# A change to a kernel

A Trainium2 kernel in raw Bass. Each change is traced through the code before it is run; then its result is given, and at the end why.

## The inputs

From the reference program:

~~~python
D_MODEL = 1024
BATCH = 1
SEQ = 256
DEPTH = 2
POOL_WINDOWS = (2, 4, 8, 16)
N_POOL_GROUPS = 4
POOL_GROUP_DIM = 64
POOL_WIDTH = N_POOL_GROUPS * POOL_GROUP_DIM
DIFF_HEADS = 6
DIFF_HEAD_DIM = 64
DIFF_V_DIM = 2 * DIFF_HEAD_DIM
DIFF_QK = 2 * DIFF_HEADS * DIFF_HEAD_DIM
DIFF_WIDTH = DIFF_HEADS * DIFF_V_DIM
DIFF_QBLOCK = 128
CONV_CH = 256
CONV_WIDTH = 31
MOBA_HEADS = 6
MOBA_HEAD_DIM = 128
MOBA_WIDTH = MOBA_HEADS * MOBA_HEAD_DIM
MOBA_BLOCK = 256
MOBA_TOPK = 3
MOBA_QCHUNK = 16
MIX_WIDTH = POOL_WIDTH + DIFF_WIDTH
AB_IN = POOL_WIDTH + 2 * DIFF_QK + DIFF_WIDTH
CD_IN = 2 * CONV_CH + 3 * MOBA_WIDTH
D_FF = -(-8 * D_MODEL // (3 * 256)) * 256
N_AB = (DEPTH + 1) // 2
N_CD = DEPTH // 2
EPS = 1e-6
NEG = -1e30
kernel_name = "hybrid_pool_diffattn_conformer_moba_trunk"
_drawn_inputs = setup_inputs
def setup_inputs(seed: int = 0) -> dict:
    key = jax.random.key(seed)
    ks = jax.random.split(key, 20)
    f32 = jnp.float32
    def nrm(k, shape, s):
        return jax.random.normal(k, shape, f32) * s
    return {
        "x": nrm(ks[0], (BATCH, SEQ, D_MODEL), 1.0),
        "norm_mix_g": 1.0 + nrm(ks[1], (DEPTH, D_MODEL), 0.02),
        "norm_ffn_g": 1.0 + nrm(ks[2], (DEPTH, D_MODEL), 0.02),
        "norm_final_g": 1.0 + nrm(ks[3], (D_MODEL,), 0.02),
        "ab_w_in": nrm(ks[4], (N_AB, D_MODEL, AB_IN), D_MODEL ** -0.5),
        "ab_w_out": nrm(ks[5], (N_AB, MIX_WIDTH, D_MODEL), MIX_WIDTH ** -0.5),
        "pool_w": nrm(ks[6], (N_AB, N_POOL_GROUPS, POOL_GROUP_DIM, POOL_GROUP_DIM), POOL_GROUP_DIM ** -0.5),
        "pool_scale": 1.0 + nrm(ks[7], (N_AB, POOL_WIDTH), 0.02),
        "diff_lambda": nrm(ks[8], (N_AB, 4, DIFF_HEAD_DIM), 0.1),
        "diff_subln_g": 1.0 + nrm(ks[9], (N_AB, DIFF_V_DIM), 0.02),
        "cd_w_in": nrm(ks[10], (N_CD, D_MODEL, CD_IN), D_MODEL ** -0.5),
        "cd_w_out": nrm(ks[11], (N_CD, MIX_WIDTH, D_MODEL), MIX_WIDTH ** -0.5),
        "conv_w": nrm(ks[12], (N_CD, CONV_WIDTH, CONV_CH), CONV_WIDTH ** -0.5),
        "conv_b": nrm(ks[13], (N_CD, CONV_CH), 0.02),
        "conv_ln_g": 1.0 + nrm(ks[14], (N_CD, CONV_CH), 0.02),
        "conv_ln_b": nrm(ks[15], (N_CD, CONV_CH), 0.02),
        "ffn_w_gate": nrm(ks[16], (DEPTH, D_MODEL, D_FF), D_MODEL ** -0.5),
        "ffn_w_up": nrm(ks[17], (DEPTH, D_MODEL, D_FF), D_MODEL ** -0.5),
        "ffn_w_down": nrm(ks[18], (DEPTH, D_FF, D_MODEL), D_FF ** -0.5),
    }
def setup_inputs(seed=0):
    import zlib
    import numpy as np
    out = dict(_drawn_inputs(seed))
    spreads = {}
    factors = {'norm_ffn_g': 3.253,
     'norm_final_g': 3.013,
     'pool_scale': 7.182,
     'diff_subln_g': 3.933,
     'conv_b': 5.781,
     'conv_ln_g': 8.0,
     'conv_ln_b': 8.0}
    for name, (base, spread) in spreads.items():
        noise = np.random.default_rng([zlib.crc32(name.encode()), seed]).standard_normal(out[name].shape)
        drawn = base * np.exp(spread * noise) if base else spread * noise
        out[name] = __import__('jax').numpy.asarray(drawn.astype(out[name].dtype))
    for name, factor in factors.items():
        out[name] = (out[name] * factor).astype(out[name].dtype)
    return out
~~~

## The kernel

This version passes the check below. Parts that the changes do not touch are left out, as marked.

~~~python
import math
from contextlib import ExitStack
import concourse.bass as bass
from concourse import mybir
F32 = mybir.dt.float32
F32R = mybir.dt.float32r
BF16 = mybir.dt.bfloat16
ALU = mybir.AluOpType
ACT = mybir.ActivationFunctionType
AX_X = mybir.AxisListType.X
P = 128
HALVES = 2
EPS = 1e-6
NEG = -1e30
POOL_WINDOWS = (2, 4, 8, 16)
LAM_INIT = 0.8 - 0.6 * math.exp(-0.3 * 0)
IDENT_MADE = 3
MASK_MADE = IDENT_MADE + 3
CONSTS_MADE = MASK_MADE + 1 + sum(1 + (w - 1) for w in POOL_WINDOWS)
CONV_SWISHED = 5
SLAB = 2048
PARTED = 4
FIRST_SLABS = 2
FIRST_PARTS = 3
RAW_SLOTS = 3
SLOTS = 6
LOADS = 2
OUT_ROWS = ((2, 0, 4, 6), (2, 4, 6, 0))
NAT = (4, 5)
# ... lines 30 to 43 stand in the diff
        counts[r] += 16 if FIRST_SLABS <= n < PARTED else 16 * LOADS
        loads.append((key, r, free[r]))
        return r, counts[r]
    def prepare(key, r, made):
        place[key] = len(preps)
        preps.append((r, made))
        free[r] = [("lo", len(preps))]
    def slab(key):
        r = ring.pop(0)
        ring.append(r)
        prepare(key, *load(key, r))
    for l in range(2):
# ... lines 56 to 61 stand in the diff
        for i in range(NCH):
            if i in SEVEN_AT[l]:
                x, y, z = ring
                if i == SEVEN_AT[l][0]:
                    free[SPARE] = (free[SPARE] or []) + [("forms", l + 1)]
                b11 = load(("block", l, i, 0), x)
                b12 = load(("block", l, i + 1, 0), y)
                b22 = load(("block", l, i + 1, 1), z)
                down = load(("down", l, i - 1), SPARE)
                prepare(("b11", l, i), *b11)
                prepare(("t1", l, i), x, None)
                prepare(("t3", l, i), y, None)
                prepare(("t2", l, i), x, None)
                b21 = load(("block", l, i, 1), y)
                place["raw", l, i] = (b11, b12, b22, b21)
                prepare(("down", l, i - 1), *down)
                prepare(("b22", l, i), *b22)
                prepare(("b21", l, i), *b21)
                free[y].append(("sum", 4 * units + 4))
                prepare(("t4", l, i), x, None)
                prepare(("down", l, i + 1), *load(("down", l, i + 1), SPARE))
                ring[:] = [z, y, x]
# ... lines 84 to 91 left out
        place["end", l] = len(preps)
    return loads, preps, place
# ... lines 94 to 102 left out
def trunk(nc, x, x_cols, norm_mix_g, norm_ffn_g, norm_final_g, params_in, slabs, out):
    SEQ, D = x.shape
    KC = D // P
# ... lines 106 to 112 left out
    HALFD = D // 2
    assert SEQ == 2 * P and D == 1024 and DFF == NCH * 256 and POOL == 256 and CONV == 256
    loads, preps, place = places()
# ... lines 116 to 118 left out
    SLABS = len(preps)
    assert slabs.shape[0] == len(loads) and params_in.shape[1] == 4 * P + 2 * (TAPS + 4)
# ... lines 121 to 125 left out
        return place["down", l, i]
    def seven_no(l, i):
        return len(SEVEN_AT[0]) * l + SEVEN_AT[l].index(i)
    def ends_mixed(l, a):
        return l == 0 and a == NCH - 3
    def in_seven(l, i):
        return i in SEVEN_AT[l] or i - 1 in SEVEN_AT[l]
    ctx = ExitStack()
    with ctx:
        def sb(name, shape, dt=F32):
            return ctx.enter_context(nc.sbuf_tensor(name, shape, dt))
        def sem(name):
            return ctx.enter_context(nc.semaphore(name))
        raw = sb("raw", [P, RAW_SLOTS, SLAB])
        w_hi = sb("w_hi", [P, SLOTS, SLAB], F32R)
        w_lo = sb("w_lo", [P, SLOTS, SLAB], F32R)
        xT = sb("xT", [P, KC, 2, HALVES, P], F32R)
# ... lines 143 to 150 stand in the diff
        chan_half = sb("chan_half", [P, 2, 2])
        ident = sb("ident", [P, P])
        ident_b = sb("ident_b", [P, P], BF16)
        mask_b = sb("mask_b", [P, 4, P], BF16)
        sumsq = sb("sumsq", [P, 5])
        rscale = sb("rscale", [P, HALVES])
        power = sb("power", [P, 4])
        meansq = sb("meansq", [P, 4])
        rstd = sb("rstd", [P, 4])
        rmax = sb("rmax", [P, 8])
        nmax = sb("nmax", [P, 8])
        sums = sb("sums", [P, 8])
        coef = sb("coef", [P, 8])
        rsum = sb("rsum", [P, 8])
        osq = sb("osq", [P, 4])
        lam_t = sb("lam_t", [P, 4])
        stats = sb("stats", [P, HALVES, 6])
        mv = sb("mv", [P, HALVES, 2])
# ... lines 169 to 177 left out
            rows = mix_sb("rows", [P, 3, SEQ])
        forms_hi = sb("forms_hi", [P, HALVES, KC, P], F32R)
        forms_lo = sb("forms_lo", [P, HALVES, KC, P], F32R)
        spare = sb("spare", [P, SLAB])
        forms = spare[:, :].rearrange("p (h k t) -> p h k t", h=HALVES, k=KC)
# ... lines 183 to 203 left out
        sum_a, sum_b, sum_c, sum_d = (
            [work[:, 4 * j:4 * j + 4, :].rearrange("p b k -> p (b k)") for j in (1, 2, 0)] + [xn[:, 0:HALFD]])
        seven_out = (sum_c, sum_b, sum_a, sum_d)
        seven_tmp = [xn[:, HALFD + 256 * j:HALFD + 256 * j + 256] for j in range(2)]
# ... lines 208 to 210 left out
        u_odd = xn[:, 0:2 * (UPAD + SEQ)].rearrange("p (b t) -> p b t", b=2)
        dT = u_sb
        ones = probT[:, 0, 0, :]
        qT, kT = qk_sb[:, 0, :, :], qk_sb[:, 1, :, :]
        gained = qk_sb[:, :, :, :].rearrange("p m s t -> p m (s t)")
        ln = xn[:, 0:HALFD].rearrange("p (n t) -> p n t", n=2)
        PAD = TAPS - 1
        conv_in = branch[:, 0:2, 0:PAD + SEQ]
        conv_acc = branch[:, 2:4, 0:SEQ]
        x_loaded = [sem(f"x_loaded{i}") for i in range(HALVES)]
        cols_loaded = [sem(f"cols_loaded{i}") for i in range(4)]
        ones_made = sem("ones_made")
        col0_hi = sem("col0_hi")
        cols_hi = sem("cols_hi")
        cols_lo = sem("cols_lo")
        rows_made = sem("rows_made")
        rows_t = sem("rows_t")
        rows_copied = sem("rows_copied")
# ... lines 229 to 235 stand in the diff
        forms_made = sem("forms_made")
        forms_hi_ready = sem("forms_hi_ready")
        forms_ready = sem("forms_ready")
        seven_copied = sem("seven_copied")
        seven_added = sem("seven_added")
        half_loaded = [sem(f"half_loaded{i}") for i in range(PARTED - FIRST_SLABS)]
        first_loaded = [sem(f"first_loaded{i}") for i in range(FIRST_SLABS * FIRST_PARTS)]
        hi_ready = sem("hi_ready")
        lo_ready = sem("lo_ready")
        slab_used = sem("slab_used")
        part_hi = sem("part_hi")
        part_lo = sem("part_lo")
        consts = sem("consts")
        acc_done = sem("acc_done")
        edge_done = sem("edge_done")
        h_added = sem("h_added")
# ... lines 252 to 289 left out
        branch_dve = sem("branch_dve")
        branch_lo = sem("branch_lo")
        pooled = sem("pooled")
        conv_step = sem("conv_step")
        up_done = sem("up_done")
        silu_done = sem("silu_done")
        act_ready = sem("act_ready")
        act_t = sem("act_t")
        summed = sem("summed")
        at_hi = sem("at_hi")
        at_lo = sem("at_lo")
        dve_chain = sem("dve_chain")
        POWS = ([("norm", 0, 0), ("norm", 0, 1)] + [("head", j, 0) for j in range(3)]
                + [("norm", st, hf) for st in (1, 2) for hf in range(2)]
                + [("ln", 0, 0)] + [("norm", st, hf) for st in (3, 4) for hf in range(2)])
        def pow_no(kind, a, b=0):
            return POWS.index((kind, a, b)) + 1
# ... lines 307 to 313 stand in the diff
        LOW_AT = [[i for i in range(2, NCH - l) if not in_seven(l, i)] for l in range(2)]
        SEVEN_HALF, SEVEN_CHUNK, SEVEN_TURN_BANK = (0, 1, 1, 0), (1, 1, 0, 0), (7, 4, 7, 6)
        LAST_TURN_BANK = (7, 4, 6, 7)
        EDGE = (0, 1)
        LAST_ACT = (2, half_of_acts(1, NCH - 1))
        TURNED = [2 * j + half for j in EDGE for half in range(HALVES)]
        def up_no(l, i):
            return (len(EDGE) + 2) * l + EDGE.index(i) + 1
        def last_up_no(q):
            return len(EDGE) + q + 1
        def turn_no(l, n):
            return len(TURNED) * l + 4 * (len(SEVEN_AT[0]) if l else 0) + TURNED.index(n) + 1
        def seven_turn_no(l, i, j):
            return len(TURNED) * (l + 1) + 4 * seven_no(l, i) + j + 1
        def turn_bank(l, a, j):
            return (LAST_TURN_BANK if ends_mixed(l, a) else SEVEN_TURN_BANK)[j]
        def sum_no(l, n):
            i, q = divmod(n, 2)
            return (2 * (NCH - len(EDGE)) - 4 * len(SEVEN_AT[0])) * l \
                + 2 * (i - len(EDGE) - 2 * sum(a < i for a in SEVEN_AT[l])) + q + 1
        def part_no(s, p=0):
            return FIRST_SLABS * p + s + 1 if s < FIRST_SLABS else FIRST_SLABS * (FIRST_PARTS - 1) + s + 1
        block = ctx.enter_context(nc.Block())
        @block.sync
        def _(sp):
            def load(n):
                key, r, free = loads[n]
                for what, count in free or ():
# ... lines 342 to 350 stand in the diff
                    for s in range(FIRST_SLABS):
                        sp.dma_start(raw[:, s, c], slabs[s, :, c]).then_inc(first_loaded[FIRST_PARTS * s + p], 16)
                    if p == 0:
                        sp.dma_start(x_rest[:, 1, :], cols_of[:, 1, :]).then_inc(cols_loaded[1], 16)
                    if p == 1:
                        sp.dma_start(x_rest[:, 2:4, :], cols_of[:, 2:4, :]).then_inc(cols_loaded[2], 16)
                for s in range(FIRST_SLABS):
# ... lines 358 to 363 stand in the diff
                    sp.wait_ge(normed, norm_no(st))
                sp.dma_start(gain[:, :], g.broadcast_to([P, D])).then_inc(gain_loaded, 16)
            def load_all(l, part):
                for n, (key, r, free) in enumerate(loads):
# ... lines 368 to 374 stand in the diff
                            sp.dma_start(params[:, :], params_in).then_inc(params_loaded, 16)
            def load_x():
                sp.wait_ge(cols_lo, KC)
                for half in range(HALVES):
                    sp.dma_start(h[:, half, :], x[half * P:(half + 1) * P, :]).then_inc(x_loaded[half], 16)
            for l in range(2):
                load_all(l, "mix")
                load_gain(2 * l + 1)
                load_all(l, "out")
                load_all(l, "ffn")
                load_gain(2 * l + 2)
            for b in range(2):
                c = slice(b * HALFD, (b + 1) * HALFD)
                sp.wait_ge((normed, last_scaled)[b], (norm_no(4) + 1, 1)[b])
                sp.dma_start(out[0:P, c], h[:, 0, c]).then_inc(out_stored, 16)
            sp.wait_ge(normed, norm_no(4) + 2)
            sp.dma_start(out[P:2 * P, 3 * D // 4:], h[:, 1, 3 * D // 4:]).then_inc(out_stored, 16)
            sp.wait_ge(normed, norm_no(4) + 3)
            sp.wait_ge(last_scaled, 2)
            sp.dma_start(out[P:2 * P, 0:3 * D // 4], h[:, 1, 0:3 * D // 4]).then_inc(out_stored, 16)
            sp.wait_ge(out_stored, 16 * 2 * HALVES)
        @block.gpsimd
        def _(pool):
# ... lines 398 to 406 left out
            assert made[0] == IDENT_MADE
# ... lines 408 to 413 left out
            for g, w in enumerate(POOL_WINDOWS):
                r = slice(64 * (g % 2), 64 * (g % 2) + 64)
# ... lines 416 to 418 left out
            assert made[0] == CONSTS_MADE
            for n, (kind, a, b) in enumerate(POWS):
# ... lines 421 to 423 left out
                elif kind == "head":
                    o, i, e = osq[:, :], osq[:, :], power[:, :]
                else:
                    o, i, e = rstd[:, 2:4], meansq[:, 2:4], power[:, 0:2]
                nc.gpsimd.tensor_tensor(o, i, e, ALU.pow).then_inc(pow_done, 1)
        @block.scalar
        def _(act):
            A = nc.scalar.activation
            def split_hi(s):
                r, made = preps[s]
                act.wait_ge(raw_loaded[r], made)
                if s >= SLOTS:
                    act.wait_ge(slab_used, s - SLOTS + 1)
                c = slice((FIRST_PARTS * 512 if s < FIRST_SLABS else SLAB // 2) if s < PARTED else 0, SLAB)
                A(w_hi[:, s % SLOTS, c], raw_of(r, c), ACT.Copy).then_inc(hi_ready, 1)
            def split_sum_hi(l, i, name):
                s = place[name, l, i]
                act.wait_ge(block_sum, 4 * seven_no(l, i) + SUMS.index(name) + 1)
                act.wait_ge(slab_used, s - SLOTS + 1)
                A(w_hi[:, s % SLOTS, :], raw_of(preps[s][0]), ACT.Copy).then_inc(hi_ready, 1)
# ... lines 444 to 450 stand in the diff
                        act.wait_ge(cols_loaded[0], 16)
                    act.wait_ge(cols_loaded[min(k, 2 + k // 4)], 16)
                    A(xT_hi[:, :, k, :], x_in[k].rearrange("p (n t) -> p n t", n=HALVES), ACT.Copy,
                      scale=gcol[:, k:k + 1]).then_inc(cols_hi, 1)
            def split_his(*slabs):
                for s in slabs:
                    if s < SLABS:
                        split_hi(s)
            def norm_squares(st, half):
                for b in range(2):
                    if st == 0:
                        if b == 0:
                            act.wait_ge(x_loaded[half], 16)
                    else:
                        act.wait_ge(h_added, 4 * (st - 1) + 2 * half + b + 1)
                    if b == 1 or half == 1 or st > 0:
                        act.wait_ge(squared, 4 * st + 2 * half + b)
                    A(xn[:, b * HALFD:(b + 1) * HALFD], h[:, half, b * HALFD:(b + 1) * HALFD], ACT.Square,
                      accum_out=sumsq[:, 2 * half + b:2 * half + b + 1]).then_inc(squared, 1)
            def norm_hi(st, half, blocks=(0, 1)):
                for b in blocks:
                    act.wait_ge(normed_t, norm_no(st, half, b) + 1)
                    A(xT_hi[:, half, 4 * b:4 * b + 4, :], bank[:, 6 + b, :].rearrange("p (k t) -> p k t", k=4),
                      ACT.Copy).then_inc(xt_hi, 1)
            def q_evac(g, sub=0):
                if g == 0:
                    act.wait_ge(*((q_done, 1) if sub == 0 else (slab_used, mix0[0] + NAT[0] + 2)))
                    A(qT[:, sub, :], bank[:, Q_FIRST[sub], 0:SEQ], ACT.Copy).then_inc((q_half, q_copied)[sub], 1)
                    return
                act.wait_ge(q_done, g + 1)
                A(qT.rearrange("p s t -> p (s t)"), bank[:, QK_BANKS[g][0], :], ACT.Copy).then_inc(q_copied, 1)
# ... lines 482 to 497 left out
            def copy_tile(j, sub):
# ... lines 499 to 504 left out
                A((qT, kT)[sub // 2][:, sub % 2, :], bank[:, QK_PAIR_BANKS[sub % 2], 0:SEQ], ACT.Copy).then_inc(tile_copied, 1)
            def normalize(j):
                act.wait_ge(rsum_ready, j + 1)
                for q, pq in ((0, p0), (1, p1)):
                    for hd in range(2):
                        last = A(pq[:, hd, :], pq[:, hd, :], ACT.Copy, scale=rsum[:, 4 * q + hd:4 * q + hd + 1])
                last.then_inc(probs_ready, 1)
            def probT_evac(l, j):
                g = 3 * l + j
                for hd in range(1 + l):
                    act.wait_ge(prob_t, 2 * g + hd + 1)
                    A(probT[:, hd, :, :].rearrange("p b q -> p (b q)"), bank[:, PROB_T_BANKS[j][hd], 0:3 * P],
                      ACT.Copy).then_inc(probT_a, 1)
# ... lines 518 to 523 left out
            def y_hi_evac(l, j):
                act.wait_ge(y_t, 3 * l + j + 1)
                A(yT_hi[:, :, 2 + 2 * j:4 + 2 * j, :],
                  bank[:, Y_BANK[l][j], :].rearrange("p (h k t) -> p h k t", h=2, k=2), ACT.Copy).then_inc(y_hi, 1)
            def mix0_act():
# ... lines 529 to 532 left out
                for half in range(HALVES):
                    act.wait_ge(pow_done, pow_no("norm", 0, half))
                    act.wait_ge(slab_used, 3)
                    A(v[:, half, 0:512], bank[:, 4 + half, :], ACT.Copy, scale=rstd[:, half:half + 1])\
                        .then_inc(nat_copied, 1)
                for half in range(HALVES):
                    act.wait_ge(slab_used, 4)
                    A(u_sb[:, half, :], bank[:, 6 + half, 0:POOL], ACT.Copy, scale=rstd[:, half:half + 1])
                    A(v[:, half, 512:768], bank[:, 6 + half, 256:512], ACT.Copy, scale=rstd[:, half:half + 1])\
                        .then_inc(nat_copied, 1)
                act.wait_ge(rows_t, 1)
                for i in range(2):
                    last = A(rT[:, i, :], bank[:, R_BANK, 0:SEQ], ACT.Copy)
# ... lines 546 to 549 left out
                A(u_in[:, :, UPAD:], bank[:, 6, :].rearrange("p (c t) -> p c t", c=2), ACT.Copy).then_inc(branch_act, 1)
# ... lines 551 to 567 left out
                for c in range(2):
                    A(yT_hi[:, :, c, :], bank[:, POOL_BANK, c * 256:(c + 1) * 256].rearrange("p (h t) -> p h t", h=2),
                      ACT.Copy, scale=chan[:, c, TAPS + 3:TAPS + 4]).then_inc(branch_act, 1)
# ... lines 571 to 579 left out
            def mix1_act():
# ... lines 581 to 584 left out
                def v_evac(half):
                    act.wait_ge(*((nat_done, 2) if half == 0 else (slab_used, m + 4)))
                    A(v[:, half, 0:512], bank[:, 5, :], ACT.Copy).then_inc(nat_copied, 1)
                def last_v_evac(half):
                    act.wait_ge(*((nat_done, 3) if half == 0 else (slab_used, m + 5)))
                    A(v[:, half, 512:768], bank[:, 4 + half, 0:256], ACT.Copy).then_inc(nat_copied, 1)
# ... lines 591 to 600 left out
                A(conv_in[:, :, PAD:PAD + SEQ], bank[:, 6, :].rearrange("p (c t) -> p c t", c=2), ACT.Copy,
# ... lines 602 to 640 left out
                A(yT_hi[:, :, 0:2, :].rearrange("p h c t -> p c h t"),
                  conv_acc.rearrange("p c (h t) -> p c h t", h=2), ACT.Copy, scale=0.5).then_inc(branch_act, 1)
                split_his(f + 2)
            def last_squares():
                for n, c in enumerate((slice(0, HALFD), slice(HALFD, HALFD + 256))):
                    act.wait_ge(h_added, 15 + n)
                    act.wait_ge(squared, 18 + n)
                    A(xn[:, c], h[:, 1, c], ACT.Square, scale=float(D) ** -0.5, accum_out=sumsq[:, 2 + n:3 + n])\
                        .then_inc(squared, 1)
            def last_scale(half):
                act.wait_ge(pow_done, pow_no("norm", 4, half))
                act.wait_ge(gain_used, 2 + half)
                c = slice(0, HALFD) if half else slice(HALFD, 2 * HALFD)
                A(h[:, half, c], gained[:, 1 - half, :], ACT.Copy, scale=rstd[:, half:half + 1]).then_inc(last_scaled, 1)
            def ffn_act(l):
# ... lines 656 to 662 left out
                def at_hi_evac(n, p, ip, half):
                    act.wait_ge(act_t, turn_no(l, n))
                    A(actT_hi[:, half, 2 * ip:2 * ip + 2, :].rearrange("p k t -> p (k t)"),
                      bank[:, 6 + p, 0:256], ACT.Copy).then_inc(at_hi, 1)
# ... lines 667 to 671 left out
                for b in range(2):
                    act.wait_ge(xt_lo, norm_no(2 * l + 1, 0, b) + 1)
                    A(forms[:, 0, 4 * b:4 * b + 4, :], bank[:, 6 + b, :].rearrange("p (k t) -> p k t", k=4),
                      ACT.Copy).then_inc(x_kept, 1)
# ... lines 676 to 687 left out
                def pair_low(i, q):
# ... lines 689 to 694 left out
                    A(gate_up[:, q, :, :], bank[:, b:b + 2, SEQ:2 * SEQ], ACT.Copy).then_inc(low_copied, 1)
# ... lines 696 to 698 left out
                def act_hi(n, q, ip):
                    act.wait_ge(act_ready, U + n + 1)
                    A(actT_hi[:, :, 2 * ip + q, :], act_sb[:, q, :].rearrange("p (h t) -> p h t", h=HALVES),
                      ACT.Copy).then_inc(at_hi, 1)
# ... lines 703 to 739 left out
                def forms_split():
                    act.wait_ge(forms_made, l + 1)
                    A(forms_hi[:, :, :, :], forms[:, :, :, :], ACT.Copy).then_inc(forms_hi_ready, 1)
                def seven_copy(a):
                    act.wait_ge(slab_used, place["b11", l, a] + 1)
                    act.wait_ge(act_ready, U + 2 * a - 1)
                    A(sum_a, bank[:, 4, :], ACT.Copy).then_inc(seven_copied, 1)
# ... lines 747 to 751 left out
                def seven_hi(a, j):
                    act.wait_ge(act_t, seven_turn_no(l, a, j))
                    half, ip = SEVEN_HALF[j], half_of_acts(l, a + SEVEN_CHUNK[j])
                    A(actT_hi[:, half, 2 * ip:2 * ip + 2, :].rearrange("p k t -> p (k t)"),
                      bank[:, turn_bank(l, a, j), 0:256], ACT.Copy).then_inc(at_hi, 1)
# ... lines 757 to 778 left out
                for i in range(2, NCH - 1):
                    if i + 1 in SEVEN_AT[l]:
                        chunk_before_seven(i, half_of_acts(l, i))
                    elif i + 2 in SEVEN_AT[l]:
# ... lines 783 to 785 left out
                    elif i in SEVEN_AT[l]:
                        seven(i)
                    elif not in_seven(l, i):
# ... lines 789 to 807 left out
                    norm_hi(st, 0)
                    split_his(nxt + 2)
                    norm_squares(st, 1)
                    split_his(nxt + 3)
                else:
                    last_scale(0)
                    last_squares()
                    last_scale(1)
            act.dma_start(first_cols, x_cols[:, 0:KC + SEQ]).then_inc(cols_loaded[0], 16)
            act.wait_ge(consts, 1)
            A(lam_t[:, 0:1], power[:, 0:1], ACT.Copy)
            for p in range(FIRST_PARTS):
                if p:
                    cols_his(p)
                part_his(0, p)
                part_his(1, p)
            cols_his(3)
# ... lines 825 to 832 stand in the diff
            mix1_act()
            ffn_act(1)
        @block.vector
        def _(dve):
            V = nc.vector
            chain = [0]
            def link(ins):
                chain[0] += 1
                ins.then_inc(dve_chain, 1)
                dve.wait_ge(dve_chain, chain[0])
            def split_lo(s):
                dve.wait_ge(hi_ready, s + 1)
                c = slice((FIRST_PARTS * 512 if s < FIRST_SLABS else SLAB // 2) if s < PARTED else 0, SLAB)
                V.tensor_tensor(w_lo[:, s % SLOTS, c], raw_of(preps[s][0], c),
                                w_hi[:, s % SLOTS, c].bitcast(F32), ALU.subtract).then_inc(lo_ready, 1)
            def split_lo_half(s, n):
                dve.wait_ge(hi_ready, s + 1)
                c = slice(n * SLAB // 2, (n + 1) * SLAB // 2)
                part = V.tensor_tensor(w_lo[:, s % SLOTS, c], raw_of(preps[s][0], c),
                                       w_hi[:, s % SLOTS, c].bitcast(F32), ALU.subtract)
                if n:
                    part.then_inc(lo_ready, 1)
# ... lines 855 to 861 stand in the diff
                    if s < SLABS:
                        split_lo(s)
            def cols_los(*ks):
                for k in ks:
                    if k == 0:
                        dve.wait_ge(cols_loaded[0], 16)
                        V.tensor_scalar(xT_hi[:, :, 0, :], x_in[0].rearrange("p (n t) -> p n t", n=HALVES), gcol[:, 0:1],
                                        None, ALU.mult).then_inc(col0_hi, 1)
                        dve.wait_ge(col0_hi, 1)
                    else:
                        dve.wait_ge(cols_hi, k)
                    V.scalar_tensor_tensor(xT_lo[:, :, k, :], x_in[k].rearrange("p (n t) -> p n t", n=HALVES),
                                           gcol[:, k:k + 1], xT_hi[:, :, k, :].bitcast(F32), ALU.mult, ALU.subtract)\
                        .then_inc(cols_lo, 1)
            def norm_rows():
                for half in range(HALVES):
                    n = 2 * half
                    dve.wait_ge(squared, n + 2)
                    link(V.tensor_scalar(meansq[:, half:half + 1], sumsq[:, n:n + 1], D * EPS, None, ALU.add))
                    V.tensor_scalar(meansq[:, half:half + 1], meansq[:, half:half + 1], sumsq[:, n + 1:n + 2],
                                    1.0 / D, ALU.add, ALU.mult).then_inc(pow_asked, 1)
# ... lines 883 to 887 left out
            def norm_add(st, half):
                for b in range(2):
# ... lines 890 to 895 left out
                    if st == 4:
                        dve.wait_ge(gain_loaded, 16 * st)
                        dve.wait_ge(h_added, 4 * (st - 1) + 2 * half + b + 1)
                        V.tensor_tensor(gained[:, b, :], hp, gain[:, b * HALFD:(b + 1) * HALFD],
                                        ALU.mult).then_inc(gain_used, 1)
            def norm_scale(st, half, meanwhile=None):
                n = 4 * st + 2 * half
                dve.wait_ge(squared, n + 1)
                link(V.tensor_scalar(meansq[:, half:half + 1], sumsq[:, 2 * half:2 * half + 1],
                                     D * EPS, None, ALU.add))
                dve.wait_ge(squared, n + 2)
                V.tensor_scalar(meansq[:, half:half + 1], meansq[:, half:half + 1],
                                sumsq[:, 2 * half + 1:2 * half + 2], 1.0 / D, ALU.add, ALU.mult)\
# ... lines 909 to 917 left out
                for b in range(2):
                    c = slice(b * HALFD, (b + 1) * HALFD)
                    V.scalar_tensor_tensor(xn[:, c], h[:, half, c], rstd[:, half:half + 1], gain[:, c],
# ... lines 921 to 924 left out
            def last_columns():
                edge = slice(HALFD + 256, 2 * HALFD)
                dve.wait_ge(h_added, 15)
                dve.wait_ge(normed, norm_no(4) + 1)
                V.tensor_tensor(gained[:, 0, :], h[:, 1, 0:HALFD], gain[:, 0:HALFD], ALU.mult).then_inc(gain_used, 1)
# ... lines 930 to 938 left out
                link(V.scalar_tensor_tensor(xn[:, edge], h[:, 1, edge], 1.0 / D, h[:, 1, edge], ALU.mult, ALU.mult,
# ... lines 940 to 944 left out
                for c in (slice(3 * D // 4, D), slice(HALFD, 3 * D // 4)):
                    V.scalar_tensor_tensor(h[:, 1, c], h[:, 1, c], rstd[:, 1:2], gain[:, c],
                                           ALU.mult, ALU.mult).then_inc(normed, 1)
            def norm_lo(st, half, blocks=(0, 1)):
                for b in blocks:
                    dve.wait_ge(xt_hi, norm_no(st, half, b) + 1)
                    hi, lo = (t[:, half, 4 * b:4 * b + 4, :] for t in (xT_hi, xT_lo))
                    V.tensor_tensor(lo, bank[:, 6 + b, :].rearrange("p (k t) -> p k t", k=4), hi.bitcast(F32),
                                    ALU.subtract).then_inc(xt_lo, 1)
# ... lines 954 to 961 left out
            def maxima(l, j):
# ... lines 963 to 971 left out
                negated(slice(0, maps), 0).then_inc(nmax_ready, 1)
# ... lines 973 to 976 left out
                negated(slice(4, 4 + maps), 1).then_inc(nmax_ready, 1)
            def combine(j, parts=(0, 1)):
                for q in parts:
                    pq = (p0, p1)[q]
                    dve.wait_ge(exp_done, 2 * j + q + 1)
                    c = slice(4 * q, 4 * q + 4)
# ... lines 983 to 1023 left out
            def y_lo_evac(l, j):
                dve.wait_ge(y_hi, 3 * l + j + 1)
                if (l, j) == (0, 2):
                    for half in range(HALVES):
                        V.tensor_tensor(yT_lo[:, half, 6:8, :].rearrange("p k t -> p (k t)"),
                                        bank[:, Y_BANK[0][2], 256 * half:256 * half + 256],
                                        yT_hi[:, half, 6:8, :].rearrange("p k t -> p (k t)").bitcast(F32),
                                        ALU.subtract).then_inc((y_half_lo, y_lo)[half], 1)
                    return
                V.tensor_tensor(yT_lo[:, :, 2 + 2 * j:4 + 2 * j, :],
                                bank[:, Y_BANK[l][j], :].rearrange("p (h k t) -> p h k t", h=2, k=2),
                                yT_hi[:, :, 2 + 2 * j:4 + 2 * j, :].bitcast(F32), ALU.subtract).then_inc(y_lo, 1)
# ... lines 1036 to 1043 left out
            def lambda_coef():
                dve.wait_ge(lam_exp, 2)
                link(V.tensor_scalar(lam_t[:, 0:1], lam_t[:, 3:4], lam_t[:, 2:3], -LAM_INIT,
                                     ALU.subtract, ALU.add))
# ... lines 1048 to 1056 left out
            def pool_means():
                V.tensor_tensor(dT[0:64, :, :], u_even[0:64, :, UPAD:], per_count[0:64, :, :], ALU.mult)
                link(V.tensor_tensor(dT[64:P, :, :], u_odd[64:P, :, UPAD:], per_count[64:P, :, :], ALU.mult))
                V.tensor_tensor(dT[:, :, :], dT[:, :, :], u_in[:, :, UPAD:], ALU.subtract).then_inc(pooled, 1)
            def mix0_dve():
# ... lines 1062 to 1091 left out
                for c in range(2):
                    last = V.scalar_tensor_tensor(
                        yT_lo[:, :, c, :], bank[:, POOL_BANK, c * 256:(c + 1) * 256].rearrange("p (h t) -> p h t", h=2),
                        chan[:, c, TAPS + 3:TAPS + 4], yT_hi[:, :, c, :].bitcast(F32), ALU.mult, ALU.subtract)
# ... lines 1096 to 1124 left out
            def mix1_dve():
# ... lines 1126 to 1186 left out
                for half in range(HALVES):
                    last = V.tensor_scalar(ln[:, half, :], bank[:, 5, half * 256:(half + 1) * 256],
                                           mv[:, half, 0:1], rstd[:, 2 + half:3 + half], ALU.subtract, ALU.mult)
# ... lines 1190 to 1205 left out
                for half in range(HALVES):
                    last = V.scalar_tensor_tensor(
                        yT_lo[:, half, 0:2, :], conv_acc[:, :, half * P:(half + 1) * P], 0.5,
                        yT_hi[:, half, 0:2, :].bitcast(F32), ALU.mult, ALU.subtract)
                last.then_inc(branch_lo, 1)
            def ffn_dve(l):
# ... lines 1212 to 1216 left out
                def at_lo_evac(n, np_, ip, half):
# ... lines 1218 to 1220 left out
                    V.tensor_tensor(lo, bank[:, 6 + np_, 0:256], hi.bitcast(F32), ALU.subtract).then_inc(at_lo, 1)
                def make_forms():
# ... lines 1223 to 1228 left out
                    link(V.tensor_tensor(a21, a11, a21, ALU.subtract))
                    link(V.tensor_tensor(a11, a22, a11, ALU.subtract))
                    V.tensor_tensor(a12, a12, a11, ALU.subtract).then_inc(forms_made, 1)
# ... lines 1232 to 1278 left out
                def act_lo(n, q, ip):
                    dve.wait_ge(at_hi, U + n + 1)
                    V.tensor_tensor(actT_lo[:, :, 2 * ip + q, :], act_sb[:, q, :].rearrange("p (h t) -> p h t", h=HALVES),
                                    actT_hi[:, :, 2 * ip + q, :].bitcast(F32), ALU.subtract).then_inc(at_lo, 1)
# ... lines 1283 to 1295 left out
                def split_forms():
                    dve.wait_ge(forms_hi_ready, l + 1)
                    V.tensor_tensor(forms_lo[:, :, :, :], forms[:, :, :, :], forms_hi[:, :, :, :].bitcast(F32),
                                    ALU.subtract).then_inc(forms_ready, 1)
                def block_add(a, m):
                    raws = place["raw", l, a]
                    for r, made in ((raws[0], raws[1]), (raws[2],), (), (raws[3],))[m]:
                        dve.wait_ge(raw_loaded[r], made)
                    x, y, z, e = (raw_of(r) for r, _ in raws)
                    o, p, q = ((x, y, x), (y, z, y), (x, z, x), (x, e, x))[m]
                    V.tensor_tensor(o, p, q, ALU.subtract).then_inc(block_sum, 1)
# ... lines 1307 to 1351 left out
                def seven_act_lo(a, j):
# ... lines 1353 to 1355 left out
                    V.tensor_tensor(lo, bank[:, turn_bank(l, a, j), 0:256], hi.bitcast(F32),
                                    ALU.subtract).then_inc(at_lo, 1)
# ... lines 1358 to 1391 left out
                for i in range(2, NCH - 1):
                    if i + 1 in SEVEN_AT[l]:
                        chunk_before_seven(i, half_of_acts(l, i))
                    elif i + 2 in SEVEN_AT[l]:
# ... lines 1396 to 1398 left out
                    elif i in SEVEN_AT[l]:
                        seven(i)
                    elif not in_seven(l, i):
# ... lines 1402 to 1424 left out
                    norm_scale(st, 0)
                    split_los(nxt + 1)
                    norm_lo(st, 0)
                    norm_add(st, 1)
                    split_los(nxt + 2)
                    norm_scale(st, 1)
                    split_los(nxt + 3)
                else:
                    norm_add(st, 0)
                    norm_scale(st, 0, first_columns)
                    last_columns()
            V.memset(ones, 1.0).then_inc(ones_made, 1)
            for p in range(FIRST_PARTS):
                cols_los(p)
                part_los(0, p)
                part_los(1, p)
            cols_los(3)
# ... lines 1442 to 1449 stand in the diff
            mix1_dve()
            ffn_dve(1)
        @block.tensor
        def _(pe):
            T = nc.tensor
            def keep_warm(n):
                for _ in range(n):
                    T.matmul(bank[:, 5, 0:P], ones, ones, start=True, stop=True)
            def split_product(o, st_hi, st_lo, mv_hi, mv_lo, first, last):
                T.matmul(o, st_hi, mv_lo, start=first, stop=False)
                T.matmul(o, st_hi, mv_hi, start=False, stop=False)
                return T.matmul(o, st_lo, mv_hi, start=False, stop=last)
            def w_part(s, c0, n):
                return w_hi[:, slot(s), c0:c0 + n], w_lo[:, slot(s), c0:c0 + n]
            def unit(s, static, half, b, width=512, slabs=2, release=False, done=None, st=None,
                     midway=None):
                per = KC // slabs
# ... lines 1467 to 1480 left out
            def first_units():
                def split_done(parted, done, t, k):
                    if t < FIRST_SLABS and k % 4 < FIRST_PARTS:
                        pe.wait_ge(parted, part_no(t, k % 4))
                    elif k % 4 == 0:
                        pe.wait_ge(parted, part_no(t))
                    elif k % 4 == (FIRST_PARTS if t < FIRST_SLABS else 2):
                        pe.wait_ge(done, t + 1)
                for k in range(KC):
                    for u in range(2):
# ... lines 1491 to 1494 left out
                        split_done(part_hi, hi_ready, t, k)
# ... lines 1496 to 1513 left out
            def norm_transposes(st, half, blocks=(0, 1)):
                for b in blocks:
# ... lines 1516 to 1518 left out
                    for k in range(4):
                        last = T.transpose(bank[:, 6 + b, k * P:(k + 1) * P], xn[:, (4 * b + k) * P:(4 * b + k + 1) * P],
# ... lines 1521 to 1569 left out
            def scores(l, j):
# ... lines 1571 to 1574 left out
                elif l == 0:
# ... lines 1576 to 1582 left out
                if l == 0:
                    T.matmul(bank[:, b0, :].rearrange("p (m k) -> p m k", m=4), ident_b[:, :], mask_b[:, :, :],
                             start=True, stop=False)
                    def early(i, sub):
                        r, c = slice(64 * i, 64 * i + 64), (2 * sub + i) * P
                        return T.matmul(bank[:, b0, c:c + P], qT[r, sub, 0:P], kT[r, sub, 0:P], start=False, stop=i + sub == 2)
                    def late(i, sub):
                        r, c = slice(64 * i, 64 * i + 64), 256 * sub
                        T.matmul(bank[:, b1[i], c:c + 256], qT[r, sub, P:2 * P], kT[r, sub, :], start=sub == 0, stop=False)
                    early(0, 0)
# ... lines 1593 to 1595 left out
                    early(0, 1).then_inc(map_scored, 1)
# ... lines 1597 to 1599 left out
                    early(1, 0)
                    late(0, 1)
                    early(1, 1)
# ... lines 1603 to 1630 left out
            def weigh_values(l, j):
                for hd in range(2):
# ... lines 1633 to 1636 left out
                    head = slice((2 * j + hd) * P, (2 * j + hd + 1) * P)
# ... lines 1638 to 1653 left out
            def rows_product(s, static, half, b, act_hi, act_lo, first, last_slab, slabs=1, release=None):
                pe.wait_ge(lo_ready, s + 1)
                for k in range(2):
                    hi, lo = w_part(static, k * D + b * HALFD, HALFD)
                    last = split_product(bank[:, 2 * half + b, :], act_hi[:, k, :], act_lo[:, k, :],
                                         hi, lo, first and k == 0, last_slab and k == 1)
                if b and (half if release is None else release):
                    last.then_inc(slab_used, slabs)
                elif last_slab:
                    last.then_inc(acc_done, 1)
            def out_slab(l, o, half, blocks=(0, 1)):
                k0 = OUT_ROWS[l][o]
                for b in blocks:
                    if (l, k0, half) == (0, 6, 0):
                        pe.wait_ge(y_half_lo, 1)
                    elif k0:
# ... lines 1670 to 1683 left out
            def pool_map():
                pe.wait_ge(pooled, 1)
                for g in range(4):
                    r = slice(64 * (g % 2), 64 * (g % 2) + 64)
# ... lines 1688 to 1789 left out
            def ffn(l):
# ... lines 1791 to 1804 left out
                def down(i, n, static, half, ip, first=False, final=False, between=None, blocks=(0, 1), slabs=1, release=None):
                    pe.wait_ge(at_lo, U + n + 1)
                    for b in blocks:
                        rows_product(down_slab(l, i), static, half, b, actT_hi[:, half, 2 * ip:2 * ip + 2, :],
                                     actT_lo[:, half, 2 * ip:2 * ip + 2, :], first, final, slabs, release)
# ... lines 1810 to 1902 left out
                for i in range(2, e):
                    if i in SEVEN_AT[l]:
                        seven(i)
                    elif not in_seven(l, i):
                        chunk(i, (0,) if l == 0 and i == e - 1 else (0, 1))
                def final_by_tiles(half):
                    a_hi, a_lo = (t[:, half, 2 * LAST_ACT[l]:2 * LAST_ACT[l] + 2, :] for t in (actT_hi, actT_lo))
                    pe.wait_ge(lo_ready, down_slab(l, e) + 1)
                    for k in range(2):
                        pe.wait_ge(at_lo, U + 2 * e + 1 + k)
                        for b in range(2):
                            hi, lo = w_part(down_slab(l, e), k * D + b * HALFD, HALFD)
# ... lines 1915 to 1926 left out
                if l == 0:
                    c = e - 1 if ends_mixed(l, d) else e - 2
                    down(c, 2 * e - 1, down_slab(l, c), 1, half_of_acts(l, c), slabs=3)
# ... lines 1930 to 1933 left out
                else:
# ... lines 1935 to 1938 left out
                    for c in (0, 256):
                        for k in range(2):
                            hi, lo = w_part(down_slab(l, e), k * D + HALFD + c, 256)
# ... lines 1942 to 1949 left out
_INS = ["x", "x_cols", "norm_mix_g", "norm_ffn_g", "norm_final_g", "params_in", "slabs"]
def kernel(**inputs):
# ... lines 1952 to 1968 left out
    def columns(k0, nk, *blocks):
        return _np.concatenate([m[k0 * 128:(k0 + nk) * 128, c:c + w].reshape(nk, 128, w).transpose(1, 0, 2)
                                for m, c, w in blocks], axis=2).reshape(128, SLAB)
    def rows(m, r):
        return m[r:r + 256].reshape(2, 128, 1024).transpose(1, 0, 2).reshape(128, SLAB)
    slabs = []
    for l in range(2):
# ... lines 1976 to 1978 left out
        if l == 0:
            for k0, t in zip((0, 4), v4):
                slabs += [t, columns(k0, 4, (w_in, 0, 256), (w_in, c_v + 512, 256))]
        else:
            slabs += [columns(k0, 4, (w_in, 0, 512)) for k0 in (0, 4)] + v4 + [columns(0, 8, (w_in, c_v + 512, 256))]
        slabs += [columns(k0, 4, (w_in, c_q + 256 * j, 256), (w_in, c_k + 256 * j, 256))
                  for j in range(3) for k0 in (0, 4)]
        slabs += [rows(w_out, 128 * k0) for k0 in OUT_ROWS[l]]
# ... lines 1987 to 1989 left out
        for key, _, _ in places()[0]:
            if key[0] == "up" and key[1] == l:
                i, n = key[2:]
                slabs.append(block(i, n) if i < 2 else
                             columns(0, 8, (gate, 256 * i + 128 * n, 128), (up, 256 * i + 128 * n, 128)))
            elif key[0] == "block" and key[1] == l:
                slabs.append(block(*key[2:]))
            elif key[0] == "down" and key[1] == l:
                slabs.append(rows(down, 256 * key[2]))
    a["slabs"] = _np.stack(slabs)
# ... lines 2000 to 2009 left out
~~~

## The check

Each version is built for the chip and then run in the instruction-level simulator with its race detector on. The run must end, and the outputs must be finite and agree with the reference within bounds. A version can fail by a data race, a semaphore race, a deadlock, NaN or inf, wrong values, a read of memory that it has not written, or a refusal by the build. The simulator fills memory that was never written with NaN and refuses most reads of bytes that still belong to an earlier tile.

## Change 1, to the kernel above

~~~diff
--- before.py
+++ after.py
@@ -30,14 +30,15 @@
 NCH = 11
 SEVEN_AT = ((4, 8), (4, 8))
 SPARE = RAW_SLOTS
+EARLY = SPARE + 1
 def before(l, i):
     return i - 2 if i - 2 in SEVEN_AT[l] else i - 1
 def half_of_acts(l, i):
     return (i + sum(i - 2 >= a for a in SEVEN_AT[l])) % 2
 def places():
     loads, preps, place = [], [], {}
-    ring, counts = list(range(RAW_SLOTS)), [0] * (RAW_SLOTS + 1)
-    free = [None] * (RAW_SLOTS + 1)
+    ring, counts = list(range(RAW_SLOTS)) + [EARLY], [0] * (EARLY + 1)
+    free = [None] * (EARLY + 1)
     units = 0
     def load(key, r):
         n = len(loads)
@@ -56,6 +57,8 @@
         place["mix", l] = len(preps)
         for n in range(NAT[l] + 6):
             slab(("mix", l, n))
+            if len(loads) == PARTED:
+                ring.remove(EARLY)
         place["out", l] = len(preps)
         for n in range(4):
             slab(("out", l, n))
@@ -143,8 +146,8 @@
         yT_hi = sb("yT_hi", [P, HALVES, KC, P], F32R)
         yT_lo = sb("yT_lo", [P, HALVES, KC, P], F32R)
         h = sb("h", [P, HALVES, D])
-        xn = sb("xn", [P, D])
-        gain = sb("gain", [P, D])
+        early = sb("early", [P, SLAB])
+        xn, gain = early[:, 0:D], early[:, D:2 * D]
         work = sb("work", [P, 12, P])
         branch = sb("branch", [P, 4, TAPS - 1 + SEQ])
         params = sb("params", [P, params_in.shape[1]])
@@ -229,7 +232,7 @@
         gain_loaded = sem("gain_loaded")
         params_loaded = sem("params_loaded")
         out_stored = sem("out_stored")
-        raw_loaded = [sem(f"raw_loaded{i}") for i in range(RAW_SLOTS + 1)]
+        raw_loaded = [sem(f"raw_loaded{i}") for i in range(EARLY + 1)]
         block_sum = sem("block_sum")
         low_copied = sem("low_copied")
         x_kept = sem("x_kept")
@@ -307,7 +310,7 @@
         def slot(s):
             return s % SLOTS
         def raw_of(r, c=slice(0, SLAB)):
-            return spare[:, c] if r == SPARE else raw[:, r, c]
+            return spare[:, c] if r == SPARE else early[:, c] if r == EARLY else raw[:, r, c]
         def norm_no(st, half=0, b=0):
             return 4 * (st - 1) + 2 * half + b
         SUMS = ("t1", "t3", "t2", "t4")
@@ -342,9 +345,7 @@
                     sp.wait_ge({"lo": lo_ready, "forms": forms_ready, "sum": block_sum}[what], count)
                 for b in range(2):
                     c = slice(b * SLAB // 2, (b + 1) * SLAB // 2)
-                    own = n < PARTED and b == 0
-                    sp.dma_start(raw_of(r, c), slabs[n, :, c])\
-                        .then_inc(half_loaded[n - FIRST_SLABS] if own else raw_loaded[r], 16)
+                    sp.dma_start(raw_of(r, c), slabs[n, :, c]).then_inc(raw_loaded[r], 16)
             def load_first():
                 for p in range(FIRST_PARTS):
                     c = slice(p * 512, (p + 1) * 512)
@@ -358,6 +359,14 @@
                     for c0 in range(FIRST_PARTS * 512, SLAB, 256):
                         sp.dma_start(raw[:, s, c0:c0 + 256], slabs[s, :, c0:c0 + 256]).then_inc(raw_loaded[s], 16)
                 sp.dma_start(x_rest[:, 4:KC, :], cols_of[:, 4:KC, :]).then_inc(cols_loaded[3], 16)
+            def load_seconds():
+                for b in range(2):
+                    c = slice(b * SLAB // 2, (b + 1) * SLAB // 2)
+                    for n in range(FIRST_SLABS, PARTED):
+                        key, r, free = loads[n]
+                        assert not free
+                        sp.dma_start(raw_of(r, c), slabs[n, :, c])\
+                            .then_inc(raw_loaded[r] if b else half_loaded[n - FIRST_SLABS], 16)
             def load_gain(st):
                 g = [norm_ffn_g[0:1, :], norm_mix_g[1:2, :], norm_ffn_g[1:2, :], norm_final_g][st - 1]
                 if st > 1:
@@ -368,7 +377,8 @@
                     if key[1] == l and (key[0] if key[0] in ("mix", "out") else "ffn") == part:
                         if n == 0:
                             load_first()
-                        elif n >= FIRST_SLABS:
+                            load_seconds()
+                        elif n >= PARTED:
                             load(n)
                         if n == NAT[0] + 1:
                             load_x()
@@ -444,7 +454,7 @@
             def part_his(s, p=0):
                 act.wait_ge(first_loaded[FIRST_PARTS * s + p] if s < FIRST_SLABS else half_loaded[s - FIRST_SLABS], 16)
                 c = slice(p * 512, (p + 1) * 512) if s < FIRST_SLABS else slice(0, SLAB // 2)
-                A(w_hi[:, s, c], raw[:, s % RAW_SLOTS, c], ACT.Copy).then_inc(part_hi, 1)
+                A(w_hi[:, s, c], raw_of(preps[s][0], c), ACT.Copy).then_inc(part_hi, 1)
             def cols_his(*ks):
                 for k in ks:
                     if k == 1:
@@ -825,8 +835,9 @@
             split_his(0, 1)
             cols_his(4)
             part_his(2)
-            cols_his(5, 6, 7)
+            cols_his(5)
             part_his(3)
+            cols_his(6, 7)
             split_his(2, 3)
             mix0_act()
             ffn_act(0)
@@ -855,7 +866,7 @@
             def part_los(s, p=0):
                 dve.wait_ge(part_hi, part_no(s, p))
                 c = slice(p * 512, (p + 1) * 512) if s < FIRST_SLABS else slice(0, SLAB // 2)
-                V.tensor_tensor(w_lo[:, s, c], raw[:, s % RAW_SLOTS, c], w_hi[:, s, c].bitcast(F32), ALU.subtract)\
+                V.tensor_tensor(w_lo[:, s, c], raw_of(preps[s][0], c), w_hi[:, s, c].bitcast(F32), ALU.subtract)\
                     .then_inc(part_lo, 1)
             def split_los(*slabs):
                 for s in slabs:
@@ -1442,8 +1453,9 @@
             split_los(0, 1)
             cols_los(4)
             part_los(2)
-            cols_los(5, 6, 7)
+            cols_los(5)
             part_los(3)
+            cols_los(6, 7)
             split_los(2, 3)
             mix0_dve()
             ffn_dve(0)
~~~

### Trace

1. The diff, in order.
 - `EARLY = SPARE + 1` is 4. `ring` starts as [0, 1, 2, 4], and `counts` and `free` get 5 entries.
 - `ring.remove(EARLY)` runs once `len(loads) == PARTED`.
 - `xn` and `gain` become the two halves of one `early` tile [P, 2048].
 - `raw_loaded` gains one semaphore.
 - `raw_of` learns EARLY.
 - `load` drops its `own` case. `load_seconds` loads slabs 2 and 3 without waits, lower halves on `half_loaded`, upper halves on `raw_loaded[r]`.
 - `load_all` calls it after `load_first` and uses `load(n)` from n = 4.
 - `part_his` and `part_los` read `raw_of(preps[s][0], c)`.
 - ACT and DVE move columns 6 and 7 behind part 3.

2. The ring by hand.
 - `slab` pops the head and appends it. Loads 0, 1, 2, 3 take r = 0, 1, 2, 4, and the ring is again [0, 1, 2, 4].
 - At that point `len(loads)` is 4, so EARLY leaves and the ring is [0, 1, 2].
 - Loads 4, 5, 6 take 0, 1, 2; loads 7, 8, 9 take 0, 1, 2.
 - For l = 1 the length is far above 4, so `remove` cannot run a second time.
 - `x, y, z = ring` in the seven-product branch therefore unpacks exactly three names.

3. Do the semaphore totals match the waits?
 - For n = 0 and 1 `counts` adds 32. `load_first` sends `range(1536, 2048, 256)`, two DMAs of 16 each to `raw_loaded[s]`: 32.
 - For n = 2 it adds 16 to entry 2, and for n = 3 it adds 16 to entry 4. `load_seconds` increments `raw_loaded[r]` only when b = 1, hence 16 each, and `half_loaded[0]` and `half_loaded[1]` 16 each.
 - Load 4 takes entry 0 from 32 to 64 through its two halves. It waits on ("lo", 1), which follows the `split_hi(0)` wait at 32, so later increments cannot fill the earlier wait.
 - Load 6 takes entry 2 from 16 to 48 after lo 3, which follows `split_hi(2)` at 16. The numbers agree.

4. Does `assert not free` hold? At loads 2 and 3, `free[2]` and `free[4]` are still None, because `prepare` sets them only after the load has been recorded. `free[EARLY]` is never used afterwards.

5. Are the bytes that part 2 and part 3 read the ones that were written?
 - `preps[2][0]` is 2 and `preps[3][0]` is 4.
 - `part_his(3)` waits `half_loaded[1]` at 16 and reads `early[:, 0:1024]`, the range of the b = 0 DMA.
 - `split_hi(3)` waits `raw_loaded[4]` at 16 and reads columns 1024 to 2047, the b = 1 range.
 - The old direct index `raw[:, s % RAW_SLOTS, c]` would have read slot 0 for s = 3; that index is gone from both engines.

6. Can `xn` be overwritten while slab 3's lower half is still wanted?
 - The printed first writer is `norm_squares(0, 0)` on ACT, into `xn[:, 0:512]`, then 512 to 1023: exactly slab 3's lower half. For b = 0, half 0 its only wait is `x_loaded[0]`.
 - ACT's own reader, `part_his(3)`, is earlier, and `part_los(3)` waits for its `part_hi` increment. The DVE reader is `part_los(3)`.
 - `load_x` begins with `sp.wait_ge(cols_lo, KC)`, and `cols_lo` reaches 8 only after `cols_los(6, 7)`.
 - In the new DVE order that call stands after `part_los(3)`. The Trainium skill page on the Tensor engine states that the Vector engine is strict FIFO, and the increment fires on completion.
 - So x reaches `h`, and `x_loaded` fires, after `part_los(3)` has read. The reorder supplies the edge; with columns 6 and 7 first it would be missing.

7. Can `gain` be overwritten while slab 3's upper half is wanted?
 - `load_gain(1)` skips its `normed` wait, because that is under `if st > 1`, and writes `early[:, 1024:2048]`.
 - It follows `load_all(0, "mix")` on the sync queue. Mix for l = 0 has NAT[0] + 6 = 10 slabs.
 - Load 7 waits lo 5, load 8 lo 6, load 9 lo 7.
 - `split_lo(3)` is the fourth `lo_ready` increment and itself waits `hi_ready` at 4. Hence both readers of the upper half are finished before the gain DMA is issued.
 - The DMA that wrote the upper half completed before `split_hi(3)`, so the two DMA writes are ordered too.

8. Does the moved order block anything?
 - Sync: `load_first` and `load_seconds` have no printed waits. Load 4 needs lo 1, load 5 lo 2, then `load_x` needs `cols_lo` 8.
 - ACT: parts 0 and 1, column 3, `split_his(0, 1)`, column 4, part 2, column 5, part 3, columns 6 and 7, `split_his(2, 3)`. Every load among them is already issued, and `cols_loaded[3]` is raised at the end of `load_first`.
 - DVE follows the same sequence: `part_los(3)` waits `part_no(3)` = 2·2 + 3 + 1 = 8, and parts arrive as 1 to 6, then 7, then 8. `cols_los(6)` waits `cols_hi` at 6, the sixth ACT column.
 - None of these waits depends on `slab_used`, which starts at s = 6, so PE cannot hold them back.

9. Does PE get its operands?
 - For k = 4 it waits part 7 or 8; at k % 4 = 2 it waits `hi_ready` t + 1. All are raised as before.
 - The wait for columns is among the omitted lines; the count of `cols_lo` still rises in k order, so its meaning is unchanged.

10. Are the new operands legal?
 - `xn` and `gain` are now access patterns instead of tensors. Printed uses slice columns, or slice and rearrange, as with `u_odd` and `ln`; `gain[:, :]` is a slice too. Rows still step in dim 0.
 - The two old tiles took 4096 + 4096 bytes per partition, and `early` takes 8192, so space is unchanged. One more semaphore is small growth; the total cannot be formed.

11. Does another early user of `xn` or `gain` exist?
 - `first_cols`, `x_rest` and `gcol` are defined in omitted lines. `x_rest` is indexed to KC with 256 columns each, 2048 in all, and `load_x` waits for `cols_lo` before writing `h`, which fits a view of `h`.
 - Where `first_cols` (264 columns) lies is not printed. If it were in `early`, slab 3 would collide with it, but no printed line says so.
 - Anything kept in `xn` across the start would also be destroyed by `norm_squares(0, …)`, so the padding of `u_odd` is not made that early.

12. Weighing.
 - Every printed edge closes, and semaphore totals, ring and ranges agree.
 - The riskiest new access is the ACT Square into `xn` over slab 3's lower half, closed by `sp.wait_ge(cols_lo, KC)` together with `cols_los(6, 7)` after `part_los(3)`. The gain DMA is closed by load 9's lo 7.
 - The remaining doubt is the unseen home of `first_cols`. The forecast is that the version passes.

Verdict before the run: it passes the check (chance of passing: 85 in 100).

### Result

The version passed the check. It also gave the right result on a Trainium2 chip.

## Why change 1 passed

A near version failed with a data race:

~~~text
RaceCondition: Single-core race (core 0)
WRITE(spare) without proper synchronization with prior op READ(rows) which is DVE instruction #3, but this WRITE is only synchronized with DVE instructions through #0. The current op is SDMA packets on HWDGE queue of SP (qSPDynamicHW) engines 0,1,2,3,4,5,6,7,8,9,10,11,12,13,14,15 (#14 on engine 0).
[cut]
~~~

From that version to this one:

~~~diff
--- before.py
+++ after.py
@@ -31,4 +31,5 @@
 SEVEN_AT = ((4, 8), (4, 8))
 SPARE = RAW_SLOTS
+EARLY = SPARE + 1
 def before(l, i):
     return i - 2 if i - 2 in SEVEN_AT[l] else i - 1
@@ -37,6 +38,6 @@
 def places():
     loads, preps, place = [], [], {}
-    ring, counts = list(range(RAW_SLOTS)) + [SPARE], [0] * (RAW_SLOTS + 1)
-    free = [None] * (RAW_SLOTS + 1)
+    ring, counts = list(range(RAW_SLOTS)) + [EARLY], [0] * (EARLY + 1)
+    free = [None] * (EARLY + 1)
     units = 0
     def load(key, r):
@@ -57,9 +58,9 @@
         for n in range(NAT[l] + 6):
             slab(("mix", l, n))
+            if len(loads) == PARTED:
+                ring.remove(EARLY)
         place["out", l] = len(preps)
         for n in range(4):
             slab(("out", l, n))
-        if l == 0:
-            ring.remove(SPARE)
         for i in range(NCH):
             if i in SEVEN_AT[l]:
@@ -146,6 +147,6 @@
         yT_lo = sb("yT_lo", [P, HALVES, KC, P], F32R)
         h = sb("h", [P, HALVES, D])
-        xn = sb("xn", [P, D])
-        gain = sb("gain", [P, D])
+        early = sb("early", [P, SLAB])
+        xn, gain = early[:, 0:D], early[:, D:2 * D]
         work = sb("work", [P, 12, P])
         branch = sb("branch", [P, 4, TAPS - 1 + SEQ])
@@ -232,5 +233,5 @@
         params_loaded = sem("params_loaded")
         out_stored = sem("out_stored")
-        raw_loaded = [sem(f"raw_loaded{i}") for i in range(RAW_SLOTS + 1)]
+        raw_loaded = [sem(f"raw_loaded{i}") for i in range(EARLY + 1)]
         block_sum = sem("block_sum")
         low_copied = sem("low_copied")
@@ -310,5 +311,5 @@
             return s % SLOTS
         def raw_of(r, c=slice(0, SLAB)):
-            return spare[:, c] if r == SPARE else raw[:, r, c]
+            return spare[:, c] if r == SPARE else early[:, c] if r == EARLY else raw[:, r, c]
         def norm_no(st, half=0, b=0):
             return 4 * (st - 1) + 2 * half + b
~~~

The break most likely here is slab 3's load. `load_seconds` issues it with no wait (`assert not free`), so its target must be memory that nobody uses at the start.

The near version put `SPARE` in the ring. By the printed `raw_of`, slab 3 then landed in `spare`, and the checker reports WRITE(spare) against READ(rows): the two names share bytes. `load_first` issues 13 sync-queue DMAs (six first parts, three column loads, four upper pieces); counting from 0, slab 2's lower half is #13 and slab 3's lower half #14. That likely is the message's #14, if its numbers count DMAs from 0. The DVE read of `rows` is likely one of the first column reads; where `first_cols` lies is not printed.

This version sends slab 3 to `early = sb("early", [P, SLAB])`, whose halves are `xn` and `gain`. Their later writers are ordered: `sp.wait_ge(cols_lo, KC)`, with `cols_los(6, 7)` after `part_los(3)`, guards `xn`; load 9's wait for lo 7 guards the gain DMA.

The rule, from the message: a DMA write needs an edge from every earlier read of the same bytes, under whatever name.

The trace in hindsight. The decisive step is 6, with step 7 for the upper half: they find the new readers and close each overwrite with a printed wait.

Recounted: ring 0, 1, 2, 4, then 0, 1, 2; totals 32, 16 and 48; `part_no(3)` = 8; loads 7, 8, 9 waiting lo 5, 6, 7. 

Step 11 rested on left-out lines: the homes of `first_cols` and `x_rest` are not printed, and "fits a view of `h`" is a guess. Its doubt, that `first_cols` might lie in `early`, is settled for the checker by the pass: such an overlap would be an unordered DMA write. Step 9's column wait is left out as well, and the pass settles it.

To carry over. When a load that waits for nothing is given an extra landing buffer, list every tensor that shares those bytes, under any name, and check who reads them at the start and which wait orders their next writer after the load's readers.
